# A change to a kernel

A Trainium2 kernel in Tile for eight cores. Each change is traced through the code before it is run; then its result is given, and at the end why.

## The inputs

From the reference program:

~~~python
D_MODEL = 1024
BATCH = 1
SEQ = 1024
DEPTH = 1
DEC_BATCH = 1
DEC_SEQ = 1024
PAST_LEN = 128
N_HEADS_A = 8
HEAD_DIM_A = 64
DILATED_CONFIGS = ((128, 1), (512, 4), (2048, 16))
N_HEADS_B = 8
Q_LORA_RANK = 256
KV_LORA_RANK = 128
QK_NOPE_DIM = 64
QK_ROPE_DIM = 32
V_HEAD_DIM = 64
WIDTH_A = N_HEADS_A * HEAD_DIM_A
WIDTH_B = N_HEADS_B * V_HEAD_DIM
MIX_WIDTH = WIDTH_A + WIDTH_B
IN_PROJ_WIDTH = 3 * WIDTH_A + Q_LORA_RANK + KV_LORA_RANK + QK_ROPE_DIM
D_FF = 2816
CONV_WIDTH = 3
ROPE_THETA = 10000.0
EPS = 1e-6
Q_BLOCK = 128
NEG = -1e30
kernel_name = "hymba_dilated_mla_convffn_encoder"
_drawn_inputs = setup_float32
def setup_float32(seed: int = 0) -> dict:
    key = jax.random.key(0)
    ks = jax.random.split(key, 20)
    f32 = jnp.float32
    def w(k, shape, fan_in):
        return jax.random.normal(k, shape, f32) * (fan_in ** -0.5)
    def gain(k, shape):
        return 1.0 + 0.1 * jax.random.normal(k, shape, f32)
    return {
        "x_prompt": jax.random.normal(ks[0], (BATCH, SEQ, D_MODEL), f32),
        "x_sample": jax.random.normal(ks[1], (DEC_BATCH, DEC_SEQ, D_MODEL), f32),
        "g_attn": gain(ks[2], (DEPTH, D_MODEL)),
        "w_in": w(ks[3], (DEPTH, D_MODEL, IN_PROJ_WIDTH), D_MODEL),
        "g_q_lora": gain(ks[4], (DEPTH, Q_LORA_RANK)),
        "w_uq": w(ks[5], (DEPTH, Q_LORA_RANK, N_HEADS_B * (QK_NOPE_DIM + QK_ROPE_DIM)), Q_LORA_RANK),
        "g_kv_lora": gain(ks[6], (DEPTH, KV_LORA_RANK)),
        "w_ukv": w(ks[7], (DEPTH, KV_LORA_RANK, N_HEADS_B * (QK_NOPE_DIM + V_HEAD_DIM)), KV_LORA_RANK),
        "g_out_a": gain(ks[8], (DEPTH, WIDTH_A)),
        "g_out_b": gain(ks[9], (DEPTH, WIDTH_B)),
        "w_o": w(ks[10], (DEPTH, MIX_WIDTH, D_MODEL), MIX_WIDTH),
        "g_ffn": gain(ks[11], (DEPTH, D_MODEL)),
        "w_up": w(ks[12], (DEPTH, D_MODEL, 2 * D_FF), D_MODEL),
        "w_conv": w(ks[13], (DEPTH, CONV_WIDTH, 2 * D_FF), CONV_WIDTH),
        "b_conv": 0.02 * jax.random.normal(ks[14], (DEPTH, 2 * D_FF), f32),
        "w_down": w(ks[15], (DEPTH, D_FF, D_MODEL), D_FF),
        "g_final": gain(ks[16], (D_MODEL,)),
    }
def setup_float32(seed=0):
    import zlib
    import numpy as np
    out = dict(_drawn_inputs(seed))
    spreads = {}
    factors = {'b_conv': 5.052}
    for name, (base, spread) in spreads.items():
        noise = np.random.default_rng([zlib.crc32(name.encode()), seed]).standard_normal(out[name].shape)
        drawn = base * np.exp(spread * noise) if base else spread * noise
        out[name] = __import__('jax').numpy.asarray(drawn.astype(out[name].dtype))
    for name, factor in factors.items():
        out[name] = (out[name] * factor).astype(out[name].dtype)
    return out
def setup_inputs():
    return {k: jnp.asarray(v).astype(jnp.bfloat16) for k, v in setup_float32(0).items()}
~~~

## The kernel

This version passes the check below.

~~~python
import numpy as np
import ml_dtypes
import concourse.tile as tile
from concourse import bass, mybir
F32 = mybir.dt.float32
BF = mybir.dt.bfloat16
ACT = mybir.ActivationFunctionType
ALU = mybir.AluOpType
PE = mybir.EngineType.PE
EPS = 1e-6
GROUPS = [list(range(8))]
D, DFF = 1024, 2816
NF = DFF // 128
def input_shard_spec():
    return {}
def _bf(a):
    return np.asarray(a, np.float32).astype(ml_dtypes.bfloat16)
def _ln2_pair():
    target = 8.0 * np.log(2.0)
    best = None
    for i in range(128):
        a = 1.0 + i / 128.0
        b = float(_bf(target / a))
        err = abs(a * b - target)
        if best is None or err < best[0]:
            best = (err, a, b)
    return best[1], best[2]
def _const_tables():
    j = np.arange(128)
    c, i = j // 32, j % 32
    p = c + 4 * i
    neg = -1e30
    ca, cb = _ln2_pair()
    cols = {}
    parts = []
    pos = [0]
    def put(name, arr):
        cols[name] = (pos[0], arr.shape[1])
        parts.append(np.asarray(arr, np.float32))
        pos[0] += arr.shape[1]
    eye = np.eye(128)
    put("I", eye)
    put("aI", eye * ca)
    pm = np.zeros((128, 128))
    pm[p, j] = 1.0
    put("Pm", pm)
    put("PmT", pm.T)
    def rot(dim):
        h = dim // 2
        r = np.zeros((128, 128))
        for b in range(128 // dim):
            for d in range(dim):
                if d < h:
                    r[b * dim + d, b * dim + d + h] = -1.0
                else:
                    r[b * dim + d, b * dim + d - h] = 1.0
        return r.T
    put("RA", rot(64))
    put("RB", rot(32))
    put("o256", np.full((128, 128), 1.0 / 256))
    put("o128", np.full((128, 128), 1.0 / 128))
    put("o1024", np.full((128, 128), 1.0 / 1024))
    put("own", np.where(np.abs(p[:, None] - p[None, :]) <= 64, 0.0, neg))
    h = np.arange(64)
    q_hi = (h // 16) + 4 * (h % 16 + 16)
    q_lo = (h // 16) + 4 * (h % 16)
    put("prev", np.where(np.abs(128 + p[:, None] - q_hi[None, :]) <= 64, 0.0, neg))
    put("next", np.where(np.abs(128 + q_lo[None, :] - p[:, None]) <= 64, 0.0, neg))
    for hh in range(2):
        k = 128 * hh + np.arange(128)
        q = np.arange(256)
        d = k[:, None] - q[None, :]
        mult = (np.abs(d) <= 64).astype(int) + (d % 4 == 0).astype(int)
        put(f"m{hh}", np.where(mult == 2, cb, np.where(mult == 1, 0.0, neg)))
    sel = np.zeros((128, 2))
    sel[0, 0] = 1.0
    sel[32, 1] = 1.0
    put("sel", sel)
    return cols, _bf(np.concatenate(parts, axis=1))
def _core_tables():
    j = np.arange(128)
    p = (j // 32) + 4 * (j % 32)
    out = np.zeros((8, 128, 4 * 128 + 1), np.float32)
    for r in range(8):
        t = (128 * r + p).astype(np.float32)
        for n, dim in ((0, 64), (2, 32)):
            half = dim // 2
            inv = np.float32(10000.0) ** (-np.arange(half, dtype=np.float32) * np.float32(2.0 / dim))
            d = np.arange(128) % half
            ang = inv[d][:, None].astype(np.float32) * t[None, :]
            out[r, :, n * 128 : n * 128 + 128] = np.cos(ang)
            out[r, :, (n + 1) * 128 : (n + 1) * 128 + 128] = np.sin(ang)
        out[r, 0, 512] = 0.0 if r == 0 else 1.0
        out[r, 32, 512] = 0.0 if r == 7 else 1.0
    return out.reshape(1024, 513)
def kernel(tc: tile.TileContext, ins: dict, outs: list) -> None:
    nc = tc.nc
    cols, ctab = _const_tables()
    cdram = nc.inline_tensor(ctab, name="ctab")
    rdram = nc.inline_tensor(_core_tables(), name="rtab")
    with (
        tc.sbuf_pool(name="sb", bufs=1) as sb,
        tc.manual_schedule(engines={PE, mybir.EngineType.SP}),
    ):
        _body(tc, nc, ins, outs, sb, cols, cdram, rdram)
def _body(tc, nc, ins, outs, sb, cols, cdram, rdram):
    class Arena:
        def __init__(self, start, end):
            self.pos, self.end = start, end
        def __call__(self, shape, dtype, name):
            size = (int(np.prod(shape[1:])) * mybir.dt.size(dtype) + 31) // 32 * 32
            o = self.pos
            self.pos += size
            assert self.pos <= self.end, (name, o, size, self.end)
            return sb.tile(shape, dtype, name=name, offset=o)
    at = Arena(0, 212800)
    X = [ins["x_prompt"], ins["x_sample"]]
    pid = nc.sync.partition_id()
    nct = sum(v[1] for v in cols.values())
    nc0 = cols["RA"][0]
    ct = at([128, nct], BF, "ct")
    def C(name):
        o, n = cols[name]
        return ct[:, o : o + n]
    rt = at([128, 513], F32, "rt")
    xn = at([128, 2, D], BF, "xn")
    xh = at([64, 2, D], BF, "xh")
    vr0 = at([16, 128], BF, "vr0")
    vrA = at([128, 128], BF, "vrA")
    vrB = at([64, 128], BF, "vrB")
    gfin = at([128, D], BF, "gfin")
    vec0 = at([128, 16], F32, "vec0")
    vec = at([128, 192], F32, "vec")
    gate = at([1, 16], BF, "gate")
    w_o = at([128, 8, D], BF, "w_o")
    p_upg = at.pos
    w_upg = at([128, 8, DFF], BF, "w_upg")
    p_upv = at.pos
    w_upv = at([128, 8, DFF], BF, "w_upv")
    p_wd = at.pos
    w_d0 = at([128, NF // 2, D], BF, "w_d0")
    p_wd1 = at.pos
    w_d1 = at([128, NF // 2, D], BF, "w_d1")
    p_r = at.pos
    w_up = (w_upg, w_upv)
    fr = Arena(p_wd, p_r)
    w_in = fr([128, 8, 1952], BF, "w_in")
    w_uq = fr([128, 2, 768], BF, "w_uq")
    w_ukv = fr([128, 8, 128], BF, "w_ukv")
    hnT = fr([128, 8, 2, 128], BF, "hnT")
    hn = fr([128, 2, D], BF, "hn")
    nc.vector.memset(vr0[:], 0.0)
    nc.scalar.dma_start(out=ct[:, 0:nc0], in_=cdram[:, 0:nc0])
    nc.scalar.dma_start(out=vr0[0:8, :], in_=ins["g_attn"][0].rearrange("(r c) -> r c", c=128))
    nc.scalar.dma_start(out=vr0[8:10, :], in_=ins["g_q_lora"][0].rearrange("(r c) -> r c", c=128))
    nc.scalar.dma_start(out=vr0[10:11, :], in_=ins["g_kv_lora"][0].rearrange("(r c) -> r c", c=128))
    for s in range(2):
        nc.sync.dma_start(out=xn[:, s, :], in_=X[s][0, bass.ds(pid * 128, 128), :])
    nc.vector.memset(xh[:], 0.0)
    win = ins["w_in"][0].rearrange("(k p) c -> p k c", p=128)
    nc.sync.dma_start(out=w_in[:, :, 1536:1952], in_=win[:, :, 1536:1952])
    nc.sync.dma_start(out=w_in[:, :, 0:512], in_=win[:, :, 0:512])
    nc.sync.dma_start(out=rt[:], in_=rdram[bass.ds(pid * 128, 128), :])
    nc.sync.dma_start(out=ct[:, nc0:], in_=cdram[:, nc0:])
    nc.sync.dma_start(out=w_in[:, :, 512:1024], in_=win[:, :, 512:1024])
    nc.sync.dma_start(out=w_in[:, :, 1024:1536], in_=win[:, :, 1024:1536])
    nc.sync.dma_start(out=w_uq[:], in_=ins["w_uq"][0].rearrange("(k p) c -> p k c", p=128))
    nc.sync.dma_start(out=w_ukv[:], in_=ins["w_ukv"][0].rearrange("p (h c) -> p h c", c=128))
    wc = ins["w_conv"][0].rearrange("t (r c) -> (t r) c", c=128)
    nc.sync.dma_start(out=vrA[:], in_=wc[0:128])
    nc.sync.dma_start(out=vrB[0:4, :], in_=wc[128:132])
    nc.sync.dma_start(out=vrB[4:48, :], in_=ins["b_conv"][0].rearrange("(r c) -> r c", c=128))
    nc.sync.dma_start(out=vrB[48:56, :], in_=ins["g_ffn"][0].rearrange("(r c) -> r c", c=128))
    nc.sync.dma_start(out=vrB[56:64, 0:64], in_=ins["g_out_a"][0].rearrange("(r c) -> r c", c=64))
    nc.sync.dma_start(out=vrB[56:64, 64:128], in_=ins["g_out_b"][0].rearrange("(r c) -> r c", c=64))
    for s in range(2):
        nc.sync.dma_start(out=xh[0:1, s, :], in_=X[s][0, bass.ds((pid * 128 + 1023) % 1024, 1), :])
        nc.sync.dma_start(out=xh[32:33, s, :], in_=X[s][0, bass.ds((pid * 128 + 128) % 1024, 1), :])
    wo = ins["w_o"][0]
    nc.sync.dma_start(out=w_o[0:64, :, :], in_=wo[0:512, :].rearrange("(r p) c -> p r c", p=64))
    wup = ins["w_up"][0].rearrange("(k p) c -> p k c", p=128)
    qTA = at([128, 8, 2, 128], BF, "qTA")
    kTA = at([128, 8, 2, 128], BF, "kTA")
    vA = at([128, 8, 2, 65], BF, "vA")
    qTB = at([128, 8, 2, 128], BF, "qTB")
    kTB = at([128, 8, 2, 128], BF, "kTB")
    vB = at([128, 8, 2, 65], BF, "vB")
    osA = at([128, 10, 2, 64], BF, "osA")
    osB = [at([128, 10, 64], BF, f"osB{s}") for s in range(2)]
    k23 = at([128, 2, 4, 8, 32], BF, "k23")
    p_or = at.pos
    orA = at([128, 8, 2, 64], BF, "orA")
    orB = [at([128, 8, 64], BF, f"orB{s}") for s in range(2)]
    ohA = at([64, 8, 2, 64], BF, "ohA")
    ohB = [at([64, 8, 64], BF, f"ohB{s}") for s in range(2)]
    p_end = at.pos
    at = Arena(p_upv, p_wd)
    q_s = at([64, 8, 2, 128], BF, "q_s")
    k_s = at([64, 8, 2, 128], BF, "k_s")
    vA_s = at([128, 8, 2, 65], BF, "vA_s")
    qB_s = at([128, 8, 2, 128], BF, "qB_s")
    kB_s = at([64, 8, 2, 128], BF, "kB_s")
    kr_s = at([32, 2, 128], BF, "kr_s")
    vB_s = at([128, 8, 2, 65], BF, "vB_s")
    nc.vector.memset(qTA[64:65], 0.0)
    nc.vector.memset(kTA[64:65], 1.0)
    nc.vector.memset(qTB[96:97], 0.0)
    nc.vector.memset(kTB[96:97], 1.0)
    for t in (ohA, *ohB):
        nc.vector.memset(t[:], 0.0)
    for t in (osA, *osB):
        nc.vector.memset(t[:, 0:1], 0.0)
        nc.vector.memset(t[:, 9:10], 0.0)
    nc.vector.memset(vA_s[:, :, :, 64:65], 1.0)
    nc.vector.memset(vB_s[:, :, :, 64:65], 1.0)
    def v4(t):
        return t.rearrange("p r s t -> p r (s t)")
    with tc.collective(
        replica_groups=GROUPS,
        shared_outs=[t[:] for t in (qTA, kTA, vA, qTB, kTB, vB, orA, *orB, ohA, *ohB)],
        sems=5,
    ) as cc:
        _front(
            tc, nc, at, C, rt, xn, xh, vr0, vrA, vrB, vec0, vec, hn, hnT, w_in, w_uq, w_ukv,
            qTA, kTA, vA, qTB, kTB, vB, q_s, k_s, vA_s, qB_s, kB_s, kr_s, vB_s, cc, v4,
        )
        nc.sync.dma_start(out=gate[0:1, 0:8], in_=vB[0:1, 0, 0, 0:8])
        nc.sync.dma_start(out=w_o[64:128, :, :], in_=wo[512:1024, :].rearrange("(r p) c -> p r c", p=64))
        nc.sync.dma_start(out=gfin[:], in_=ins["g_final"][:].unsqueeze(0).to_broadcast([128, D]))
        for f0 in range(0, DFF, 704):
            nc.sync.dma_start(out=w_upg[:, :, f0 : f0 + 704], in_=wup[:, :, f0 : f0 + 704])
            if f0 < 1408:
                nc.sync.dma_start(out=w_upv[:, :, f0 : f0 + 704], in_=wup[:, :, DFF + f0 : DFF + f0 + 704])
        wdn = ins["w_down"][0].rearrange("(r p) c -> p r c", p=128)
        for r in range(8):
            nc.vector.tensor_scalar(
                out=w_o[:, r, :], in0=w_o[:, r, :], scalar1=vec[:, 184 + r : 185 + r], scalar2=None, op0=ALU.mult
            )
        def send_o(src, dst, hal, sem):
            inc = cc.remote_dma_broadcast_einops(dst, src[:, 1:9], remote_sem=sem, rearrange="R p S f -> S p R f")
            inc += cc.remote_dma_broadcast_einops(
                hal[0:1], src[127:128, 0:8], remote_sem=sem, rearrange="R p S f -> S p R f"
            )
            inc += cc.remote_dma_broadcast_einops(
                hal[32:33], src[0:1, 2:10], remote_sem=sem, rearrange="R p S f -> S p R f"
            )
            return inc
        incs = {}
        def done(ty, s):
            if ty == 0 and s == 1:
                incs[2] = send_o(v4(osA), v4(orA), v4(ohA), cc.sems[2])
            if ty == 1:
                incs[3 + s] = send_o(osB[s], orB[s], ohB[s], cc.sems[3 + s])
        at = Arena(p_wd1, p_r)
        _attention(tc, nc, sb, at, C, qTA, kTA, vA, qTB, kTB, vB, osA, osB, k23, done)
        cc.wait_inc(cc.sems[2], incs[2], acquire=[orA[:], ohA[:]])
        for s in range(2):
            cc.wait_inc(cc.sems[3 + s], incs[3 + s], acquire=[orB[s][:], ohB[s][:]])
        nc.sync.dma_start(out=gate[0:1, 8:16], in_=orB[1][0:1, 0, 0:8])
        for f0 in range(1408, DFF, 704):
            nc.sync.dma_start(out=w_upv[:, :, f0 : f0 + 704], in_=wup[:, :, DFF + f0 : DFF + f0 + 704])
        nc.sync.dma_start(out=w_d0[:], in_=wdn[:, 0 : NF // 2])
        nc.sync.dma_start(out=w_d1[:], in_=wdn[:, NF // 2 :])
    r1 = Arena(p_r, p_or)
    r2 = Arena(p_or, p_end)
    ry = Arena(p_upv, p_wd)
    ryr = Arena(p_upg, p_upv)
    _ffn(tc, nc, outs, r1, r2, ry, ryr, Arena, C, xn, xh, vec, gfin, w_o, w_up, (w_d0, w_d1), orA, orB, ohA, ohB)
def _front(
    tc, nc, at, C, rt, xn, xh, vr0, vrA, vrB, vec0, vec, hn, hnT, w_in, w_uq, w_ukv,
    qTA, kTA, vA, qTB, kTB, vB, q_s, k_s, vA_s, qB_s, kB_s, kr_s, vB_s, cc, v4,
):
    junk = at([128, D], BF, "junk")
    st = at([128, 16], F32, "st")
    mh = at([128, 4], F32, "mh")
    ropea = [at([128, 2, 2, 128], BF, f"ropea{i}") for i in range(2)]
    ropeb = [at([128, 2, 2, 128], BF, f"ropeb{i}") for i in range(2)]
    cn = at([128, 2, 416], BF, "cn")
    cT = at([128, 3, 2, 128], BF, "cT")
    kra = at([32, 2, 2, 128], BF, "kra")
    wqr = at([128, 2, 8, 32], BF, "wqr")
    nc.vector.memset(mh[:], -0.5)
    with tc.psum_pool(name="ps1", bufs=8) as ps:
        def bank():
            return ps.tile([128, 512], F32, tag="b", name="bank")
        def mm(out, lhsT, rhs, start, stop=True):
            nc.tensor.matmul(out, lhsT=lhsT, rhs=rhs, start=start, stop=stop, skip_group_check=True)
        pv = bank()
        mm(pv[:, 0:16], vr0[:], C("I")[0:16, 0:16], True)
        nc.vector.tensor_copy(vec0[:], pv[:, 0:16])
        nc.scalar.activation(junk[:], xn[:, 0, :], ACT.Square, accum_out=st[:, 0:1])
        nc.vector.scalar_tensor_tensor(
            out=hn[:, 1, :], in0=xn[:, 1, :], scalar=1.0, in1=xn[:, 1, :], op0=ALU.mult, op1=ALU.mult,
            accum_out=st[:, 1:2],
        )
        nc.vector.tensor_scalar(
            out=st[:, 0:2], in0=st[:, 0:2], scalar1=1.0 / D, scalar2=EPS, op0=ALU.mult, op1=ALU.add
        )
        nc.gpsimd.tensor_tensor(out=st[:, 4:6], in0=st[:, 0:2], in1=mh[:, 0:2], op=ALU.pow)
        for s in range(2):
            nc.vector.tensor_scalar(
                out=hn[:, s, :], in0=xn[:, s, :], scalar1=st[:, 4 + s : 5 + s], scalar2=None, op0=ALU.mult
            )
        for k2 in range(4):
            b = bank()
            for kk in range(2):
                for s in range(2):
                    k = 2 * k2 + kk
                    mm(
                        b[:, kk * 256 + s * 128 : kk * 256 + s * 128 + 128],
                        hn[:, s, k * 128 : k * 128 + 128], C("Pm"), True,
                    )
            for kk in range(2):
                k = 2 * k2 + kk
                src = b[:, kk * 256 : kk * 256 + 256].rearrange("p (s t) -> p s t", s=2)
                if kk == 0:
                    nc.scalar.activation(hnT[:, k], src, ACT.Copy, scale=vec0[:, k : k + 1])
                else:
                    nc.vector.tensor_scalar(
                        out=hnT[:, k], in0=src, scalar1=vec0[:, k : k + 1], scalar2=None, op0=ALU.mult
                    )
        def hrhs(k):
            return hnT[:, k].rearrange("p s t -> p (s t)")
        def fl(t):
            return t.rearrange("p m s t -> p (m s t)")
        def cosb(n, rows, reps):
            t = rt[0:rows, n * 128 : n * 128 + 128]
            return t.unsqueeze(1).to_broadcast([rows, reps, 128])
        bl = [bank(), bank()]
        for s in range(2):
            for k in range(8):
                mm(bl[s][:, 0:416], hnT[:, k, s, :], w_in[:, k, 1536:1952], k == 0, k == 7)
            nc.scalar.activation(junk[:, 0:256], bl[s][:, 0:256], ACT.Square, accum_out=st[:, 8 + s : 9 + s], scale=1.0 / 16)
            nc.scalar.activation(
                junk[:, 256:384], bl[s][:, 256:384], ACT.Square, accum_out=st[:, 10 + s : 11 + s],
                scale=float(128.0**-0.5),
            )
            nc.vector.tensor_copy(cn[:, s, 384:416], bl[s][:, 384:416])
        nc.vector.tensor_scalar(out=st[:, 8:12], in0=st[:, 8:12], scalar1=EPS, scalar2=None, op0=ALU.add)
        nc.gpsimd.tensor_tensor(out=st[:, 12:16], in0=st[:, 8:12], in1=mh[:], op=ALU.pow)
        for s in range(2):
            for o, n, c in ((0, 256, 12), (256, 128, 14)):
                nc.vector.tensor_scalar(
                    out=cn[:, s, o : o + n], in0=bl[s][:, o : o + n], scalar1=st[:, c + s : c + s + 1], scalar2=None,
                    op0=ALU.mult,
                )
        nc.gpsimd.tensor_copy(wqr[:], w_uq.rearrange("p k (h c) -> p k h c", c=96)[:, :, :, 64:96])
        def proj(g, hp):
            b = bank()
            for m in range(2):
                c0 = g * 512 + hp * 256 + m * 128
                for k in range(8):
                    mm(b[:, m * 256 : m * 256 + 256], w_in[:, k, c0 : c0 + 128], hrhs(k), k == 0, k == 7)
            return b
        def rope_in(b, i, n):
            src = b[:].rearrange("p (g t) -> p g t", g=4)
            for t, m in ((ropea[i], n), (ropeb[i], n + 1)):
                nc.vector.tensor_tensor(
                    out=t.rearrange("p m s t -> p (m s) t"), in0=src, in1=cosb(m, 128, 4), op=ALU.mult
                )
        def rope_out(dst, hp, i):
            for e in range(2):
                b = bank()
                mm(b[0:64], C("I")[:, 64 * e : 64 * e + 64], fl(ropea[i]), True, False)
                mm(b[0:64], C("RA")[:, 64 * e : 64 * e + 64], fl(ropeb[i]), False)
                d = dst.rearrange("p (q m e) s t -> p q m e (s t)", q=2, e=2)[:, hp, :, e]
                nc.scalar.activation(d, b[0:64].rearrange("p (m t) -> p m t", m=2), ACT.Copy)
        def latent_T():
            b0, b1 = bank(), bank()
            for s in range(2):
                for m in range(2):
                    mm(b0[:, m * 256 + s * 128 : m * 256 + s * 128 + 128], cn[:, s, m * 128 : m * 128 + 128], C("I"), True)
                mm(b1[:, s * 128 : s * 128 + 128], cn[:, s, 256:384], C("I"), True)
                mm(b1[0:32, 256 + s * 128 : 384 + s * 128], cn[:, s, 384:416], C("I"), True)
            for m in range(3):
                src = (b0, b0, b1)[m][:, (m % 2) * 256 : (m % 2) * 256 + 256].rearrange("p (s t) -> p s t", s=2)
                nc.scalar.activation(cT[:, m], src, ACT.Copy, scale=vec0[:, 8 + m : 9 + m])
            krsrc = b1[0:32, 256:512].rearrange("p (s t) -> p s t", s=2)
            for i in range(2):
                nc.vector.tensor_tensor(out=kra[:, i], in0=krsrc, in1=cosb(2 + i, 32, 2), op=ALU.mult)
        order = [(0, 0), (0, 1), (1, 0), (1, 1)]
        for n, (g, hp) in enumerate(order):
            b = proj(g, hp)
            if n:
                pg, php = order[n - 1]
                rope_out((q_s, k_s)[pg], php, (n - 1) % 2)
            rope_in(b, n % 2, 0)
            if n == 1:
                latent_T()
        sA = cc.sems[0]
        inc = cc.remote_dma_broadcast_einops(v4(qTA)[0:64], v4(q_s), remote_sem=sA, rearrange="R p S f -> S p R f")
        for s in range(2):
            b = bank()
            for k in range(8):
                mm(b[:], hnT[:, k, s, :], w_in[:, k, 1024:1536], k == 0, k == 7)
            if s == 0:
                rope_out(k_s, 1, 1)
            nc.vector.tensor_copy(vA_s[:, :, s, 0:64], b[:].rearrange("p (h d) -> p h d", h=8))
        inc += cc.remote_dma_broadcast_einops(v4(kTA)[0:64], v4(k_s), remote_sem=sA, rearrange="R p S f -> S p R f")
        inc += cc.remote_dma_broadcast_einops(v4(vA), v4(vA_s), remote_sem=sA, rearrange="R p S f -> S p R f")
        cc.wait_inc(sA, inc, acquire=[qTA[:], kTA[:], vA[:]])
        wq = w_uq.rearrange("p k (h c) -> p k h c", c=96)
        cqf = [cT[:, m].rearrange("p s t -> p (s t)") for m in range(2)]
        ckf = cT[:, 2].rearrange("p s t -> p (s t)")
        br = bank()
        for j in range(2):
            for k in range(2):
                mm(
                    br[:, j * 256 : j * 256 + 256], wqr[:, k, 4 * j : 4 * j + 4].rearrange("p h c -> p (h c)"), cqf[k],
                    k == 0, k == 1,
                )
        rope_in(br, 0, 2)
        bkr = bank()
        mm(bkr[0:32, 0:256], C("I")[0:32, 0:32], kra[:, 0].rearrange("p s t -> p (s t)"), True, False)
        mm(bkr[0:32, 0:256], C("RB")[0:32, 0:32], kra[:, 1].rearrange("p s t -> p (s t)"), False)
        nc.vector.tensor_copy(kr_s.rearrange("p s t -> p (s t)"), bkr[0:32, 0:256])
        for hp in range(4):
            b = bank()
            for e in range(2):
                mm(b[0:64, e * 256 : e * 256 + 256], w_ukv[:, 2 * hp + e, 0:64], ckf, True)
            if hp % 2:
                nc.scalar.activation(fl(kB_s[:, 2 * hp : 2 * hp + 2]), b[0:64, :], ACT.Copy)
            else:
                nc.vector.tensor_copy(fl(kB_s[:, 2 * hp : 2 * hp + 2]), b[0:64, :])
        sB = cc.sems[1]
        inc = cc.remote_dma_broadcast_einops(v4(kTB)[0:64], v4(kB_s), remote_sem=sB, rearrange="R p S f -> S p R f")
        inc += cc.remote_dma_broadcast_einops(v4(kTB)[64:96], kr_s.rearrange("p s t -> p (s t)"), remote_sem=sB, repeat="R p f -> S p R f")
        for s in range(2):
            b = bank()
            mm(b[:], cT[:, 2, s, :], w_ukv[:, :, 64:128], True)
            nc.vector.tensor_copy(vB_s[:, :, s, 0:64], b[:].rearrange("p (h d) -> p h d", h=8))
        inc += cc.remote_dma_broadcast_einops(v4(vB), v4(vB_s), remote_sem=sB, rearrange="R p S f -> S p R f")
        for hp in range(4):
            b = bank()
            for e in range(2):
                h = 2 * hp + e
                for k in range(2):
                    mm(b[0:64, e * 256 : e * 256 + 256], wq[:, k, h, 0:64], cqf[k], k == 0, k == 1)
            for e in range(2):
                h = 2 * hp + e
                j, o = h // 4, 32 * (h % 4)
                mm(b[64:96, e * 256 : e * 256 + 256], C("I")[:, o : o + 32], ropea[0][:, j].rearrange("p s t -> p (s t)"), True, False)
                mm(b[64:96, e * 256 : e * 256 + 256], C("RB")[:, o : o + 32], ropeb[0][:, j].rearrange("p s t -> p (s t)"), False)
            if hp % 2:
                nc.scalar.activation(fl(qB_s[0:96, 2 * hp : 2 * hp + 2]), b[0:96, :], ACT.Copy)
            else:
                nc.vector.tensor_copy(fl(qB_s[0:96, 2 * hp : 2 * hp + 2]), b[0:96, :])
        inc += cc.remote_dma_broadcast_einops(v4(qTB)[0:96], v4(qB_s)[0:96], remote_sem=sB, rearrange="R p S f -> S p R f")
        cc.wait_inc(sB, inc, acquire=[qTB[:], kTB[:], vB[:]])
        pv = bank()
        mm(pv[:, 0:128], vrA[:], C("I"), True)
        pv2 = bank()
        mm(pv2[:, 0:64], vrB[:], C("I")[0:64, 0:64], True)
        nc.vector.tensor_copy(vec[:, 0:128], pv[:, 0:128])
        nc.vector.tensor_copy(vec[:, 128:192], pv2[:, 0:64])
        nc.vector.tensor_scalar(out=xh[:], in0=xh[:], scalar1=rt[0:64, 512:513], scalar2=None, op0=ALU.mult)
def _attention(tc, nc, sb, at, C, qTA, kTA, vA, qTB, kTB, vB, osA, osB, k23, done):
    pown = [at([128, 8, 128], BF, f"pown{s}") for s in range(2)]
    pprev = [at([128, 8, 128], BF, "pprev")] * 2
    pnext = [at([128, 8, 128], BF, "pnext")] * 2
    p23 = [[at([128, 4, 256], BF, f"p23{h}") for h in range(2)]] * 2
    pb = [at([128, 1024], BF, f"pb{n}") for n in range(3)]
    vm4 = at([128, 4, 2, 2, 65], BF, "vm4")
    for s in range(2):
        nc.vector.tensor_copy(
            k23[0:65, s].rearrange("p c r i -> p r c i"), kTA[0:65, :, s].rearrange("p r (c i) -> p r c i", c=4)
        )
    rec = at([128, 8, 4], F32, "rec")
    nc.vector.memset(pprev[0][:], 0.0)
    nc.vector.memset(pnext[0][:], 0.0)
    vm4v = vm4.rearrange("p c h s d -> p c h (s d)")
    vAv = vA.rearrange("p (h r) s d -> p h r (s d)", h=2)
    for c in range(4):
        for r in range(4):
            nc.vector.tensor_copy(vm4v[32 * r : 32 * r + 32, c], vAv[32 * c : 32 * c + 32, :, r])
    with tc.psum_pool(name="ps2", bufs=2) as ps:
        def mm(out, lhsT, rhs, start):
            nc.tensor.matmul(out, lhsT=lhsT, rhs=rhs, start=start, stop=True, skip_group_check=True)
        def big():
            return ps.tile([128, 1024], F32, tag="S", name="S", bufs=2)
        def acc():
            return ps.tile([128, 4, 128], F32, tag="O", name="O", bufs=4)
        def s_own(s):
            S = big()
            for b in range(2):
                mm(S[:, b * 512 : b * 512 + 512], C("aI"), C("own").unsqueeze(1).to_broadcast([128, 4, 128]), True)
            for R in range(8):
                mm(S[:, R * 128 : R * 128 + 128], kTA[0:65, R, s], qTA[0:65, R, s], False)
            nc.scalar.activation(pown[s].rearrange("p r t -> p (r t)"), S[:], ACT.Exp, scale=0.125)
        def s_half(s):
            S = big()
            mm(S[:, 0:512], C("aI"), C("prev").unsqueeze(1).to_broadcast([128, 8, 64]), True)
            mm(S[:, 512:1024], C("aI"), C("next").unsqueeze(1).to_broadcast([128, 8, 64]), True)
            qv = qTA.rearrange("p r s (c i) -> p r s c i", c=4)
            for R in range(8):
                if R > 0:
                    mm(S[:, R * 64 : R * 64 + 64], kTA[0:65, R, s], qv[0:65, R - 1, s, :, 16:32], False)
                if R < 7:
                    mm(S[:, 512 + R * 64 : 576 + R * 64], kTA[0:65, R, s], qv[0:65, R + 1, s, :, 0:16], False)
            for t, o, src in ((pprev[s], 16, S[:, 0:512]), (pnext[s], 0, S[:, 512:1024])):
                nc.scalar.activation(
                    t.rearrange("p r (c i) -> p (r c) i", c=4)[:, :, o : o + 16],
                    src.rearrange("p (r i) -> p r i", i=16), ACT.Exp, scale=0.125,
                )
        def s_23(s, h):
            S = big()
            for b in range(2):
                mm(S[:, b * 512 : b * 512 + 512], C("aI"), C(f"m{h}").unsqueeze(1).to_broadcast([128, 2, 256]), True)
            for c in range(4):
                mm(
                    S[:, c * 256 : c * 256 + 256], k23[0:65, s, c, 4 * h : 4 * h + 4].rearrange("p r i -> p (r i)"),
                    qTA[0:65, :, s, 32 * c : 32 * c + 32], False,
                )
            nc.scalar.activation(p23[s][h].rearrange("p c q -> p (c q)"), S[:], ACT.Exp, scale=0.125)
        def s_b(s, R, n):
            S = big()
            for b in range(2):
                mm(S[:, b * 512 : b * 512 + 512], kTB[0:97, R, s], qTB[0:97, 4 * b : 4 * b + 4, s], True)
            nc.scalar.activation(pb[n % 3][:], S[:], ACT.Exp, scale=float(96.0 ** -0.5))
        O = {}
        def pv_own(s):
            O[0, s] = [acc(), acc()]
            for R in range(8):
                mm(O[0, s][R // 4][:, R % 4, 0:65], pown[s][:, R], vA[:, R, s], R % 4 == 0)
        def pv_half(s):
            for R in range(8):
                o = O[0, s][R // 4][:, R % 4, 0:65]
                if R < 7:
                    mm(o, pprev[s][:, R + 1], vA[:, R + 1, s], False)
                if R > 0:
                    mm(o, pnext[s][:, R - 1], vA[:, R - 1, s], False)
        def pv_23(s, h):
            for R in range(8):
                for c in range(4):
                    mm(
                        O[0, s][R // 4][32 * c : 32 * c + 32, R % 4, 0:65],
                        p23[s][h][:, c, R * 32 : R * 32 + 32], vm4[:, c, h, s], False,
                    )
            if h == 1:
                norm(0, s)
        def pv_b(s, R, n):
            if R == 0:
                O[1, s] = [acc(), acc()]
            for q in range(8):
                mm(
                    O[1, s][q // 4][:, q % 4, 0:65], pb[n % 3][:, q * 128 : q * 128 + 128], vB[:, R, s],
                    R == 0 and q % 4 == 0,
                )
            if R == 7:
                norm(1, s)
        def norm(ty, s):
            for b in range(2):
                o = O[ty, s][b]
                r = rec[:, (ty * 2 + s) * 2 + b, :]
                nc.vector.reciprocal(r, o[:, :, 64])
                nc.vector.tensor_tensor(
                    out=(osB[s][:, 1 + 4 * b : 5 + 4 * b] if ty else osA[:, 1 + 4 * b : 5 + 4 * b, s]), in0=o[:, :, 0:64],
                    in1=r.unsqueeze(2).to_broadcast([128, 4, 64]), op=ALU.mult,
                )
            done(ty, s)
        steps = []
        for s in range(2):
            steps.append((lambda s=s: s_own(s), lambda s=s: pv_own(s)))
            steps.append((lambda s=s: s_half(s), lambda s=s: pv_half(s)))
            for h in range(2):
                steps.append((lambda s=s, h=h: s_23(s, h), lambda s=s, h=h: pv_23(s, h)))
        n = 0
        for s in range(2):
            for R in range(8):
                steps.append((lambda s=s, R=R, n=n: s_b(s, R, n), lambda s=s, R=R, n=n: pv_b(s, R, n)))
                n += 1
        prev = None
        for S_, PV_ in steps:
            S_()
            if prev:
                prev()
            prev = PV_
        prev()
def _ffn(tc, nc, outs, r1, r2, ry, ryr, Arena, C, xn, xh, vec, gfin, w_o, w_up, w_d, orA, orB, ohA, ohB):
    NT = 3
    x2T = r1([128, 8, 260], BF, "x2T")
    hT = r1([128, 8, 260], BF, "hT")
    rsb = r1([128, 260], F32, "rsb")
    s4 = r1([128, 4], F32, "s4")
    s4h = r1([64, 4], F32, "s4h")
    fs = r1([128, 8], F32, "fs")
    fe = r1([128, 4], F32, "fe")
    p = r1.pos
    aT = r1([128, NF, 256], BF, "aT")
    ov = Arena(p, r1.pos)
    onm = ov([128, 8, 2, 128], BF, "onm")
    onh = ov([64, 8, 2, 128], BF, "onh")
    sg = [r1([128, 2, 128], BF, f"sg{i}") for i in range(NT)]
    tv = [r1([128, 2, 128], F32, f"tv{i}") for i in range(2)]
    p = r2.pos
    oT = r2([128, 8, 260], BF, "oT")
    tv.append(r2([128, 2, 128], F32, "tv2"))
    ov = Arena(p, r2.pos)
    tg = [ov([128, 2, 128], F32, f"tg{i}") for i in range(NT)]
    sqf = [r2([128, 260], BF, f"sqf{i}") for i in range(4)]
    y = [ry([128, D], BF, f"y{s}") for s in range(2)]
    junk = ry([128, D], BF, "junk2")
    yr = [ryr([128, 8, D], BF, f"yr{s}") for s in range(2)]
    nc.vector.memset(fe[:], -0.5)
    for ty in range(2):
        for n, dst, out, rA, rB in ((128, s4, onm, orA, orB), (64, s4h, onh, ohA, ohB)):
            for s in range(2):
                src = rB[s][0:n] if ty else rA[0:n, :, s]
                acc = dst[:, 2 * ty + s : 2 * ty + s + 1]
                j = out[:, :, s, ty * 64 : ty * 64 + 64]
                if n == 128:
                    nc.vector.scalar_tensor_tensor(
                        out=j, in0=src, scalar=1.0, in1=src, op0=ALU.mult, op1=ALU.mult, accum_out=acc
                    )
                else:
                    nc.scalar.activation(j, src, ACT.Square, accum_out=acc)
            for s in ((0, 1),) if not ty else ((0,), (1,)):
                d = dst[:, 2 * ty + s[0] : 2 * ty + s[-1] + 1]
                nc.vector.tensor_scalar(out=d, in0=d, scalar1=1.0 / 512, scalar2=EPS, op0=ALU.mult, op1=ALU.add)
                nc.gpsimd.tensor_tensor(out=d, in0=d, in1=fe[0:n, 0 : len(s)], op=ALU.pow)
            for s in range(2):
                nc.vector.tensor_scalar(
                    out=out[:, :, s, ty * 64 : ty * 64 + 64], in0=rB[s][0:n] if ty else rA[0:n, :, s],
                    scalar1=dst[:, 2 * ty + s : 2 * ty + s + 1], scalar2=None, op0=ALU.mult,
                )
    with tc.psum_pool(name="ps3", bufs=8) as ps:
        def bank():
            return ps.tile([128, 512], F32, tag="pr", name="pr")
        def mm(out, lhsT, rhs, start):
            nc.tensor.matmul(out, lhsT=lhsT, rhs=rhs, start=start, stop=True, skip_group_check=True)
        def halo_cols(b, s):
            return b[:, s * 130 : s * 130 + 130 : 129]
        for R in range(8):
            b = bank()
            for s in range(2):
                mm(b[:, s * 130 + 1 : s * 130 + 129], onm[:, R, s], C("PmT"), True)
                mm(halo_cols(b, s), onh[:, R, s], C("sel")[0:64], True)
            if R % 2:
                nc.scalar.activation(oT[:, R], b[:, 0:260], ACT.Copy)
            else:
                nc.vector.tensor_copy(oT[:, R], b[:, 0:260])
        ssb = bank()[:, 0:260]
        def ss_mm(m):
            mm(ssb, C("o1024"), sqf[m % 4], m == 0)
        for m in range(8):
            b = bank()
            for s in range(2):
                mm(b[:, s * 130 + 1 : s * 130 + 129], xn[:, s, m * 128 : m * 128 + 128], C("I"), s == 0)
                mm(halo_cols(b, s), xh[:, s, m * 128 : m * 128 + 128], C("sel")[0:64], False)
            for R in range(8):
                mm(b[:, 0:260], w_o[:, R, m * 128 : m * 128 + 128], oT[:, R], False)
            if m > 1:
                ss_mm(m - 2)
            nc.scalar.activation(sqf[m % 4][:], b[:, 0:260], ACT.Square)
            nc.vector.tensor_copy(x2T[:, m], b[:, 0:260])
        ss_mm(6)
        ss_mm(7)
        nc.vector.tensor_scalar(out=rsb[:], in0=ssb, scalar1=EPS, scalar2=None, op0=ALU.add)
        nc.gpsimd.tensor_tensor(out=rsb[:], in0=rsb[:], in1=fe[:, 0:1].to_broadcast([128, 260]), op=ALU.pow)
        for m in range(8):
            nc.vector.scalar_tensor_tensor(
                out=hT[:, m], in0=x2T[:, m], scalar=vec[:, 176 + m : 177 + m], in1=rsb[:], op0=ALU.mult, op1=ALU.mult
            )
        for f in range(NF):
            i = f % NT
            for g in range(2):
                b = bank()
                for k in range(8):
                    mm(b[:, 0:260], w_up[g][:, k, f * 128 : f * 128 + 128], hT[:, k], k == 0)
                t = (tg, tv)[g][i]
                v = b[:, 0:260].rearrange("p (s t) -> p s t", s=2)
                ch = g * NF + f
                w0 = vec[:, ch : ch + 1]
                w1 = vec[:, 44 + ch : 45 + ch]
                w2 = vec[:, 88 + ch : 89 + ch]
                nc.scalar.activation(t[:], v[:, :, 1:129], ACT.Identity, scale=w1, bias=vec[:, 132 + ch : 133 + ch])
                nc.vector.scalar_tensor_tensor(out=t[:], in0=v[:, :, 0:128], scalar=w0, in1=t[:], op0=ALU.mult, op1=ALU.add)
                nc.vector.scalar_tensor_tensor(out=t[:], in0=v[:, :, 2:130], scalar=w2, in1=t[:], op0=ALU.mult, op1=ALU.add)
            nc.scalar.activation(sg[i][:], tg[i][:], ACT.Silu)
            nc.gpsimd.tensor_tensor(
                out=aT[:, f].rearrange("p (s t) -> p s t", s=2), in0=sg[i][:], in1=tv[i][:], op=ALU.mult
            )
        for s in range(2):
            b = [bank(), bank()]
            for m in range(8):
                mm(b[m // 4][:, (m % 4) * 128 : (m % 4) * 128 + 128], x2T[:, m, s * 130 + 1 : s * 130 + 129], C("I"), m % 4 == 0)
            for e in range(2):
                for f in range(NF):
                    mm(b[e][:], aT[:, f, s * 128 : s * 128 + 128], w_d[f // 11][:, f % 11, e * 512 : e * 512 + 512], False)
            for e in range(2):
                nc.scalar.activation(
                    junk[:, e * 512 : e * 512 + 512], b[e][:], ACT.Square, accum_out=fs[:, 4 * s + e : 4 * s + e + 1]
                )
            r = fs[:, 4 * s + 2 : 4 * s + 3]
            nc.vector.tensor_tensor(out=r, in0=fs[:, 4 * s : 4 * s + 1], in1=fs[:, 4 * s + 1 : 4 * s + 2], op=ALU.add)
            nc.vector.tensor_scalar(out=r, in0=r, scalar1=1.0 / D, scalar2=EPS, op0=ALU.mult, op1=ALU.add)
            nc.gpsimd.tensor_tensor(out=r, in0=r, in1=fe[:, 0:1], op=ALU.pow)
            for e in range(2):
                nc.vector.scalar_tensor_tensor(
                    out=y[s][:, e * 512 : e * 512 + 512], in0=b[e][:], scalar=r, in1=gfin[:, e * 512 : e * 512 + 512],
                    op0=ALU.mult, op1=ALU.mult,
                )
            with tc.collective(replica_groups=GROUPS, shared_outs=[yr[s][:]], sems=1) as cy:
                inc = cy.remote_dma_broadcast_einops(yr[s][:], y[s][:], remote_sem=cy.sems[0], repeat="R p f -> S p R f")
                cy.wait_inc(cy.sems[0], inc, acquire=[yr[s][:]])
            nc.sync.dma_start(out=outs[s][0].rearrange("(r p) f -> p r f", p=128), in_=yr[s][:])
~~~

## The check

Each version is built for the chip and then run in the instruction-level simulator with its race detector on. The run must end, and the outputs must be finite and agree with the reference within bounds. A version can fail by a data race, a semaphore race, a deadlock, NaN or inf, wrong values, a read of memory that it has not written, or a refusal by the build. The simulator fills memory that was never written with NaN and refuses most reads of bytes that still belong to an earlier tile. Tile gives a tile its slot at its first write; tiles of one tag take their slots in the order in which the code first writes them, while other ready work may be reordered; a deadlock over slots is found when the kernel is built. The race detector takes semaphore waits and drains, with what follows from them, as order. Queue order serves between TensorE's matmuls and transposes, except in the row-tile case below; on another engine it does not order a compute instruction's write after an earlier compute instruction's read, whatever the distance. It also counts as data races, when nothing orders them, two engines on one PSUM bank and 32-partition quadrant, reads included; two matmuls from different row tiles of one tiling mode into one bank and quadrant; and two Pool instructions in which different Q7 cores both read or both write the same 16 partitions, the cores being counted from each operand's start partition. A wait on an engine's compute instruction covers its earlier compute instructions. Most reads of SBUF or PSUM bytes last written under another tensor's name are refused, padding included.

## Change 1, to the kernel above

~~~diff
--- before.py
+++ after.py
@@ -580,7 +580,11 @@
     NT = 3
     x2T = r1([128, 8, 260], BF, "x2T")
     hT = r1([128, 8, 260], BF, "hT")
-    rsb = r1([128, 260], F32, "rsb")
+    diag = r1([128, 260], F32, "diag")
+    onef = r1([128, 128], F32, "onef")
+    rsc = r1([128, 3], F32, "rsc")
+    chunks = ((0, 128), (128, 128), (256, 4))
+    nc.vector.memset(onef[:], 1.0)
     s4 = r1([128, 4], F32, "s4")
     s4h = r1([64, 4], F32, "s4h")
     fs = r1([128, 8], F32, "fs")
@@ -639,9 +643,10 @@
                 nc.scalar.activation(oT[:, R], b[:, 0:260], ACT.Copy)
             else:
                 nc.vector.tensor_copy(oT[:, R], b[:, 0:260])
-        ssb = bank()[:, 0:260]
+        ssb = bank()
         def ss_mm(m):
-            mm(ssb, C("o1024"), sqf[m % 4], m == 0)
+            for i, (o, n) in enumerate(chunks):
+                mm(ssb[0:n, i : i + 1], sqf[m % 4][:, o : o + n], C("o1024")[:, 0:1], m == 0 and i == 0)
         for m in range(8):
             b = bank()
             for s in range(2):
@@ -655,11 +660,18 @@
             nc.vector.tensor_copy(x2T[:, m], b[:, 0:260])
         ss_mm(6)
         ss_mm(7)
-        nc.vector.tensor_scalar(out=rsb[:], in0=ssb, scalar1=EPS, scalar2=None, op0=ALU.add)
-        nc.gpsimd.tensor_tensor(out=rsb[:], in0=rsb[:], in1=fe[:, 0:1].to_broadcast([128, 260]), op=ALU.pow)
+        nc.vector.tensor_scalar(out=rsc[:], in0=ssb[:, 0:3], scalar1=EPS, scalar2=None, op0=ALU.add)
+        nc.gpsimd.tensor_tensor(out=rsc[:], in0=rsc[:], in1=fe[:, 0:3], op=ALU.pow)
+        rsb = bank()
+        for i, (o, n) in enumerate(chunks):
+            nc.vector.tensor_scalar(
+                out=diag[0:n, o : o + n], in0=C("I")[0:n, 0:n], scalar1=rsc[0:n, i : i + 1], scalar2=None, op0=ALU.mult
+            )
+            mm(rsb[:, o : o + n], onef[0:n], diag[0:n, o : o + n], True)
         for m in range(8):
             nc.vector.scalar_tensor_tensor(
-                out=hT[:, m], in0=x2T[:, m], scalar=vec[:, 176 + m : 177 + m], in1=rsb[:], op0=ALU.mult, op1=ALU.mult
+                out=hT[:, m], in0=x2T[:, m], scalar=vec[:, 176 + m : 177 + m], in1=rsb[:, 0:260], op0=ALU.mult,
+                op1=ALU.mult,
             )
         for f in range(NF):
             i = f % NT
~~~

### Trace

1. Hunks in the diff's order.
 - `_ffn` setup: `rsb` (SBUF, F32 [128, 260]) goes. `diag` F32 [128, 260], `onef` F32 [128, 128] and `rsc` F32 [128, 3] come from arena `r1`. `chunks` is a Python tuple, and `onef` gets a Vector memset of 1.0.
 - `ssb`: now a whole `bank()` of tag `pr`. `ss_mm` issues three matmuls per call, with `sqf` as stationary operand and one column of `o1024` as moving operand.
 - After `ss_mm(7)`: Vector reads `ssb[:, 0:3]` into `rsc`, Pool does the pow, and `rsb` becomes a PSUM bank filled by three F32 matmuls from `diag`.
 - `hT` loop: `in1` is now `rsb[:, 0:260]` in PSUM.

2. Does arena `r1` still hold everything? It spans `p_r` to `p_or`: five 4096-byte tiles (qTA, kTA, qTB, kTB, k23), vA and vB at 2080 each, osA 2560, and two osB at 1280. That is 20480 + 4160 + 5120 = 29760 bytes. The old use is x2T and hT 8320, rsb 1056 after rounding, four small tiles 128, aT 11264, sg 1536, tv 2048, which gives 24352. `diag` replaces `rsb` at the same size, and `onef` adds 512 and `rsc` 32, giving 24896. This fits. The overlay `Arena(p, r1.pos)` starts after `fe` and still covers aT's 11264 bytes, where `onm` and `onh` take 8192.

3. Who owned the bytes of the new tiles? `diag` sits at 8320 to 9376 and `onef` at 9376 to 9888 of the region, both inside old `vA` (8192 to 10272). The old `rsb`, `s4` and `fe` also lay in `vA`. The attention matmuls read `vA` before `_ffn` writes there, the remote writes into it were covered by `cc.wait_inc(sA, inc, acquire=[qTA[:], kTA[:], vA[:]])`, and Tile tracks the overlap for the new memset. `onef[:]` is written whole before it is read. No fault here.

4. Are the `ss_mm` operands legal? `sqf[m % 4][:, o : o + n]` is BF [128, n] with n = 128, 128, 4, and the moving operand `C("o1024")[:, 0:1]` is BF [128, 1]. The output is [n, 1] F32 from partition 0. K is 128 on both sides, and M of 128 or 4 is allowed. The value is the sum over partitions of x² / 1024 for one token, which is the same mean as before, now laid out by partition.

5. Which accumulation flags does it run with? `m == 0 and i == 0` is true once. At m = 0, i = 0 the output covers 128 partitions, so by the Trainium skill's PSUM page the bits of the whole bank on all four quadrants are cleared. At m = 0, i = 1 column 1 has clear bits and overwrites. At i = 2, column 2 on partitions 0 to 3 overwrites. At m = 4 and m = 7 all three add. The sums in the named places are correct. The bits set on partitions 4 to 31 of column 2 do not write data there; that page says the inactive partitions' data is untouched.

6. Which bytes of `ssb` are therefore written under its name? Column 0 on partitions 0 to 127, column 1 on partitions 0 to 127, and column 2 on partitions 0 to 3 only, because the last chunk is `(256, 4)`. No memset or other write touches `ssb`.

7. What reads it? `nc.vector.tensor_scalar(out=rsc[:], in0=ssb[:, 0:3], scalar1=EPS, ...)`. The access is [128, 3], so it includes column 2 on partitions 4 to 127: 124 words that `ssb` never wrote.

8. What do those words hold? Tag `pr` has `bufs=8`. The R loop first writes eight tiles, R = 0 to 7, filling all eight slots. Banks for m = 0, 1, 2 are first written next. `ssb` is first written in `ss_mm(0)`, called under `if m > 1` at m = 2, so it is the twelfth tile and must take a reused slot, by rotation that of R = 3. In any slot, an R tile wrote `b[:, s * 130 + 1 : s * 130 + 129]` with 128 output partitions, so for s = 0 columns 1 to 128 were written on every partition. Column 2 on partitions 4 to 127 of `ssb` thus holds an earlier tile's words.

9. Could the stale words be harmless? Numerically they are: later reads use `rsc[0:n, i : i + 1]`, which for i = 2 is `rsc[0:4, 2:3]`. The check, however, refuses the read itself: most reads of bytes last written under another tensor's name are refused. The read happens in the `tensor_scalar` whatever becomes of the results, so this suspicion does not close.

10. Does the build refuse anything earlier? The pow on Pool uses `rsc` and `fe[:, 0:3]`, both SBUF, with `fe` [128, 4] fully memset. `diag` takes BF `C("I")[0:n, 0:n]` with an F32 pointer scalar on the same partitions, all in SBUF. The F32 matmul pairs `onef[0:n]` with `diag[0:n, o : o + n]`, both F32, K = n, with output [128, n]. K = 4 starts at partition 0. The `hT` instruction has a single PSUM tensor input, `rsb`, with x2T in SBUF, within the rule of one PSUM tensor input for VectorE. Nothing here is refused.

11. Does `rsb` lose data or race? Each of its three matmuls has `start` True. The flag clears bits, not data, and the column ranges 0:128, 128:256 and 256:260 are disjoint with no later accumulation, so all 260 columns stay right. The diag writers on Vector touch SBUF only, so no second engine is on the bank until the `hT` loop, which depends on all three matmuls. The third matmul's four rows start at row 0, so its row tile overlaps the others rather than sitting in a separate one.

12. Does slot use deadlock? `ssb` holds one slot through the m loop, leaving seven for `b`. After Vector's read it is released. `rsb` holds one slot until the last `hT` write, and the f loop's matmuls need `hT` anyway. PE is in code order, and `rsb`'s matmuls come before the f loop's. No cycle.

13. Weighing: space, flags, operand types, values and slots all close. The [128, 3] read of `ssb` when column 2 was written on four partitions does not; it occurs on every schedule and comes before any output. The forecast is a refusal in the simulator for reading bytes that still belong to an earlier tile.

Verdict before the run: it reads memory that it has not written, or goes out of bounds (chance of passing: 4 in 100).

### Result

The version read memory that it had not written, or went out of bounds.

~~~text
concourse.bass_interp.WorkerFailure: Worker process crashed during simulation: 1 (exit code 1), 2 (exit code 1), 3 (exit code 1), 4 (exit code 1), 5 (exit code 1), 6 (exit code 1), 7 (exit code 1), 8 (exit code 1)
Worker 1 raised RuntimeError: Attempt to read data for psum tensor pr_1169 (id: 78) accessed memory that's potentially conflicting with
- pr_1133 (line 632, id: 72)
(The other workers' errors are in this exception's `raised`, and on stderr.)
~~~

## Trying a fix

Steps 6 to 9 found it: pr_1169 is ssb, whose column 2 is written on partitions 0 to 3 only; pr_1133, its slot's former tile, is likely an R-loop bank. Add and pow must both follow chunks, since the whole-tile pow would read rsc[4:128, 2] unwritten once only the add shrinks.

~~~diff
--- before.py
+++ after.py
@@ -661,6 +661,8 @@
         ss_mm(6)
         ss_mm(7)
-        nc.vector.tensor_scalar(out=rsc[:], in0=ssb[:, 0:3], scalar1=EPS, scalar2=None, op0=ALU.add)
-        nc.gpsimd.tensor_tensor(out=rsc[:], in0=rsc[:], in1=fe[:, 0:3], op=ALU.pow)
+        for i, (o, n) in enumerate(chunks):
+            r = rsc[0:n, i : i + 1]
+            nc.vector.tensor_scalar(out=r, in0=ssb[0:n, i : i + 1], scalar1=EPS, scalar2=None, op0=ALU.add)
+            nc.gpsimd.tensor_tensor(out=r, in0=r, in1=fe[0:n, 0:1], op=ALU.pow)
         rsb = bank()
         for i, (o, n) in enumerate(chunks):
~~~

Each add now reads only the words that ss_mm wrote, and each pow and diag line reads only the rsc words that the add wrote. The loop has three adds and three pows, all from partition 0, and takes no new space. The F32 matmuls with K = 4 and the PSUM in1 of the hT loop are untested behind the first refusal, but each looks legal, so a pass is likely. Chance of passing: 88 in 100.

The patched version passed the check.

The run confirms that, with add and pow taken by chunk, the F32 matmuls with K = 4 and the PSUM `in1` of the `hT` loop also pass; the patched version was not run on a chip. The patch cures the fault: no word outside the chunks is read any more. It gives up no part of the change and adds no wait for its own sake, only two more adds and two more pows. The printed code shows no other place to mend.

## Why change 1 failed

The deciding rule is the check's: most reads of bytes last written under another tensor's name are refused, this `tensor_scalar`'s among them, whatever becomes of the result. Before the change, each `ss_mm` matmul wrote `ssb` on all 128 partitions and all 260 columns, exactly what the add read.

By the code as printed, the stale words would do no harm on a chip (not run): column 2 of `rsc` is used only as `rsc[0:4, 2:3]`, so the stale lanes go unused.

The trace in hindsight. Steps 6 to 9 decided it. Recounted: 29760 bytes in the arena against 24896 used, 8 + 3 + 1 = 12 for the place of `ssb`, and 124 unwritten words. "by rotation that of R = 3" in step 8 rested on a guess and is probably false: line 632 of the message is the `ps.tile` line in `bank()` and names no loop trip, but ids 78 and 72 lie six apart, and if ids follow the `tile()` calls, the call six before that of `ssb` is the one of R = 2. The finding does not need it. The patched version keeps the `ssb` flags, the F32 matmuls on `diag`, the four-row last chunk and the PSUM operand of the `hT` loop, so its pass bears out steps 5, 11 and 12, and step 10 except for the wide pow with `fe[:, 0:3]`, which it no longer has, for this check, not for the chip.

To carry over. When a reduction is re-laid out so that tokens sit on partitions in chunks, compare the rows that each chunk's matmul writes with the rows that the one wide read takes; below a short last chunk lie words that the tile never wrote, which in a reused PSUM bank are an earlier tile's.
